# RWKV-7 stages: prep results stored from the Pool queue, and the group-norm loop of the post stage regrouped

A Trainium2 kernel in raw Bass, reviewed for correctness before it was run.

## The reference

~~~python
import math
import jax, jax.numpy as jnp
from jax import lax
import numpy as np
D_MODEL = 1024
BATCH = 1
SEQ = 2048
DEPTH = 1
RW_HEADS = 8
RW_HEAD_DIM = 64
RW_WIDTH = RW_HEADS * RW_HEAD_DIM
DECAY_LORA = 64
AAA_LORA = 64
GATE_LORA = 128
GN_EPS = 64e-5
NSA_HEADS = 8
NSA_KV_HEADS = 2
NSA_HEAD_DIM = 64
NSA_WIDTH = NSA_HEADS * NSA_HEAD_DIM
NSA_KV_WIDTH = NSA_KV_HEADS * NSA_HEAD_DIM
CMP_BLOCK = 32
CMP_STRIDE = 16
SEL_BLOCK = 64
N_SELECT = 8
WINDOW = 512
Q_BLOCK = 128
N_NSA_BRANCH = 3
FORCE_SCORE = 1e6
NEG_INF = -1e30
N_GROUPS = 4
EXPERTS_PER_GROUP = 8
N_EXPERTS = N_GROUPS * EXPERTS_PER_GROUP
TOP_K = 2
D_EXPERT = 512
ROW_BLOCK = 128
PLE_DIM = 256
NORM_EPS = 1e-6
RW_SIZES = (RW_WIDTH, RW_WIDTH, RW_WIDTH, DECAY_LORA, AAA_LORA, GATE_LORA)
REST_SIZES = (NSA_WIDTH, NSA_KV_WIDTH, NSA_KV_WIDTH, NSA_KV_WIDTH, NSA_KV_WIDTH,
              NSA_KV_WIDTH, NSA_KV_WIDTH, N_NSA_BRANCH * NSA_HEADS, D_MODEL, D_MODEL)
RW_IN = 3 * RW_WIDTH + DECAY_LORA + AAA_LORA + GATE_LORA
N_IN = RW_IN + NSA_WIDTH + 6 * NSA_KV_WIDTH + N_NSA_BRANCH * NSA_HEADS + 2 * D_MODEL
kernel_name = 'hybrid_rwkv7_nsa_hiermoe_block'
def _rmsnorm(x, g):
    xf = x.astype(jnp.float32)
    y = xf * lax.rsqrt(jnp.mean(xf * xf, axis=-1, keepdims=True) + NORM_EPS)
    return (y * g.astype(jnp.float32)).astype(x.dtype)
def _split(z, sizes):
    offs = np.cumsum(sizes)[:-1].tolist()
    return jnp.split(z, offs, axis=-1)
def _token_shift(z, mu):
    prev = jnp.pad(z, ((0, 0), (1, 0), (0, 0)))[:, :-1]
    return z + (prev - z) * mu
def _rwkv7_time_mix(zr, zk, zv, zw, za, zg, w0, w2, a0, a2, g2, k_k, k_a, r_k, ln_w, ln_b):
    B, S, _ = zr.shape
    f32 = jnp.float32
    heads = lambda t: t.reshape(B, S, RW_HEADS, RW_HEAD_DIM)
    tm = lambda t: jnp.moveaxis(t, 1, 0)
    w_raw = (w0 + jnp.tanh(zw) @ w2).astype(f32)
    decay = jnp.exp(-jnp.exp(-jax.nn.softplus(-w_raw) - 0.5))
    a = jax.nn.sigmoid((a0 + za @ a2).astype(f32))
    g = jax.nn.sigmoid(zg) @ g2
    kk = heads(zk * k_k).astype(f32)
    kk = kk / jnp.maximum(jnp.sqrt(jnp.sum(kk * kk, axis=-1, keepdims=True)), 1e-12)
    k = zk * (1 + (a - 1) * k_a)
    r_h, k_h, v_h = heads(zr).astype(f32), heads(k).astype(f32), heads(zv).astype(f32)
    a_h, w_h = heads(a), heads(decay)
    def step(state, inp):
        r_t, w_t, k_t, v_t, kk_t, a_t = inp
        sa = jnp.einsum('bhij,bhj->bhi', state, -kk_t)
        state = (state * w_t[:, :, None, :]
                 + sa[..., None] * (kk_t * a_t)[:, :, None, :]
                 + v_t[..., None] * k_t[:, :, None, :])
        return state, jnp.einsum('bhij,bhj->bhi', state, r_t)
    state0 = jnp.zeros((B, RW_HEADS, RW_HEAD_DIM, RW_HEAD_DIM), f32)
    _, o = lax.scan(step, state0, (tm(r_h), tm(w_h), tm(k_h), tm(v_h), tm(kk), tm(a_h)))
    o = jnp.moveaxis(o, 0, 1)
    mu = jnp.mean(o, axis=-1, keepdims=True)
    var = jnp.mean(jnp.square(o - mu), axis=-1, keepdims=True)
    o = ((o - mu) * lax.rsqrt(var + GN_EPS)).reshape(B, S, RW_WIDTH) * ln_w + ln_b
    bonus = jnp.sum(r_h * k_h * r_k, axis=-1, keepdims=True) * v_h
    o = (o + bonus.reshape(B, S, RW_WIDTH)) * g
    return o.astype(zr.dtype)
def _nsa(q, kc, vc, ks, vs, kw, vw, gate_logits, cmp_pos_k, cmp_pos_v,
         cmp_k_w1, cmp_k_w2, cmp_v_w1, cmp_v_w2, gate_b):
    B, S, _ = q.shape
    f32 = jnp.float32
    G, R, Dh = NSA_KV_HEADS, NSA_HEADS // NSA_KV_HEADS, NSA_HEAD_DIM
    out_dtype = q.dtype
    q = q.reshape(B, S, G, R, Dh).astype(f32) * (Dh ** -0.5)
    kv = lambda t: t.reshape(B, S, G, Dh).astype(f32)
    kc, vc, ks, vs, kw, vw = kv(kc), kv(vc), kv(ks), kv(vs), kv(kw), kv(vw)
    slopes = jnp.asarray((2.0 ** (-8.0 * np.arange(1, NSA_HEADS + 1) / NSA_HEADS))
                         .astype(np.float32).reshape(G, R))
    t_pos = jnp.arange(S)
    n_cmp = (S - CMP_BLOCK) // CMP_STRIDE + 1
    cmp_start = np.arange(n_cmp) * CMP_STRIDE
    win = cmp_start[:, None] + np.arange(CMP_BLOCK)[None, :]
    def compress(t, pos_emb, w1, w2):
        blocks = t[:, win] + pos_emb[None, None, :, None, :]
        blocks = jnp.moveaxis(blocks, 3, 2).reshape(B, n_cmp, G, CMP_BLOCK * Dh)
        return jax.nn.gelu(blocks @ w1.astype(f32)) @ w2.astype(f32)
    kcmp = compress(kc, cmp_pos_k.astype(f32), cmp_k_w1, cmp_k_w2)
    vcmp = compress(vc, cmp_pos_v.astype(f32), cmp_v_w1, cmp_v_w2)
    cmp_end = jnp.asarray(cmp_start + CMP_BLOCK - 1)
    cmp_ctr = jnp.asarray((cmp_start + 0.5 * (CMP_BLOCK - 1)).astype(np.float32))
    dist_c = t_pos.astype(f32)[:, None] - cmp_ctr[None, :]
    mask_c = cmp_end[None, :] <= t_pos[:, None]
    s_c = jnp.einsum('bqgrd,bjgd->bgrqj', q, kcmp) - slopes[..., None, None] * dist_c
    p_c = jax.nn.softmax(jnp.where(mask_c, s_c, NEG_INF), axis=-1) * mask_c
    o_cmp = jnp.einsum('bgrqj,bjgd->bqgrd', p_c, vcmp)
    n_sel = S // SEL_BLOCK
    n_pick = min(N_SELECT, n_sel)
    sel_start = np.arange(n_sel) * SEL_BLOCK
    overlap = np.clip(np.minimum(cmp_start[:, None] + CMP_BLOCK, sel_start[None, :] + SEL_BLOCK)
                      - np.maximum(cmp_start[:, None], sel_start[None, :]), 0, None) / CMP_BLOCK
    imp = jnp.einsum('bgrqj,jk->bgqk', p_c, jnp.asarray(overlap.astype(np.float32)))
    blk_t = (t_pos // SEL_BLOCK)[:, None]
    sel_blk = jnp.arange(n_sel)[None, :]
    forced = (sel_blk == 0) | (sel_blk == blk_t) | (sel_blk == blk_t - 1)
    imp = jnp.where(forced, FORCE_SCORE, jnp.where(sel_blk <= blk_t, imp, -FORCE_SCORE))
    _, sel_idx = lax.top_k(imp, n_pick)
    ks_blocks = jnp.moveaxis(ks.reshape(B, n_sel, SEL_BLOCK, G, Dh), 3, 1)
    vs_blocks = jnp.moveaxis(vs.reshape(B, n_sel, SEL_BLOCK, G, Dh), 3, 1)
    kw_pad = jnp.pad(kw, ((0, 0), (WINDOW, 0), (0, 0), (0, 0)))
    vw_pad = jnp.pad(vw, ((0, 0), (WINDOW, 0), (0, 0), (0, 0)))
    bidx = jnp.arange(B)[:, None, None, None]
    gidx = jnp.arange(G)[None, :, None, None]
    n_keys = n_pick * SEL_BLOCK
    def query_block(i):
        qs = i * Q_BLOCK
        qb = lax.dynamic_slice_in_dim(q, qs, Q_BLOCK, axis=1)
        tq = qs + jnp.arange(Q_BLOCK)
        idx = lax.dynamic_slice_in_dim(sel_idx, qs, Q_BLOCK, axis=2)
        kg = ks_blocks[bidx, gidx, idx].reshape(B, G, Q_BLOCK, n_keys, Dh)
        vg = vs_blocks[bidx, gidx, idx].reshape(B, G, Q_BLOCK, n_keys, Dh)
        kpos = (idx[..., None] * SEL_BLOCK + jnp.arange(SEL_BLOCK)).reshape(B, G, Q_BLOCK, n_keys)
        dist = (tq[None, None, :, None] - kpos)[:, :, None]
        s = (jnp.einsum('bqgrd,bgqkd->bgrqk', qb, kg)
             - slopes[None, :, :, None, None] * dist.astype(f32))
        p = jax.nn.softmax(jnp.where(dist >= 0, s, NEG_INF), axis=-1)
        o_sel = jnp.einsum('bgrqk,bgqkd->bqgrd', p, vg)
        kwb = lax.dynamic_slice_in_dim(kw_pad, qs, Q_BLOCK + WINDOW, axis=1)
        vwb = lax.dynamic_slice_in_dim(vw_pad, qs, Q_BLOCK + WINDOW, axis=1)
        kp = qs - WINDOW + jnp.arange(Q_BLOCK + WINDOW)
        dw = tq[:, None] - kp[None, :]
        mw = (dw >= 0) & (dw < WINDOW) & (kp[None, :] >= 0)
        sw = jnp.einsum('bqgrd,bkgd->bgrqk', qb, kwb) - slopes[..., None, None] * dw.astype(f32)
        pw = jax.nn.softmax(jnp.where(mw, sw, NEG_INF), axis=-1)
        o_win = jnp.einsum('bgrqk,bkgd->bqgrd', pw, vwb)
        return o_sel, o_win
    o_sel, o_win = lax.map(query_block, jnp.arange(S // Q_BLOCK))
    o_sel = jnp.moveaxis(o_sel, 0, 1).reshape(B, S, G, R, Dh)
    o_win = jnp.moveaxis(o_win, 0, 1).reshape(B, S, G, R, Dh)
    gate = jax.nn.sigmoid((gate_logits + gate_b).astype(f32)).reshape(B, S, G, R, N_NSA_BRANCH)
    o = gate[..., 0:1] * o_cmp + gate[..., 1:2] * o_sel + gate[..., 2:3] * o_win
    return o.reshape(B, S, NSA_WIDTH).astype(out_dtype)
def _hier_moe(h, w_group, b_group, w_router, b_router, w_gate_up, w_down):
    B, S, D = h.shape
    T = B * S
    A = T * TOP_K
    f32 = jnp.float32
    hf = h.reshape(T, D)
    g_logits = (hf @ w_group).astype(f32) + b_group
    g_sel = jnp.argmax(g_logits, axis=-1)
    p_group = jnp.take_along_axis(jax.nn.softmax(g_logits, axis=-1), g_sel[:, None], axis=1)
    e_logits = ((hf @ w_router).astype(f32) + b_router).reshape(T, N_GROUPS, EXPERTS_PER_GROUP)
    e_logits = jnp.take_along_axis(e_logits, g_sel[:, None, None], axis=1)[:, 0]
    top_p, top_i = lax.top_k(jax.nn.softmax(e_logits, axis=-1), TOP_K)
    gate = p_group * top_p / jnp.sum(top_p, axis=-1, keepdims=True)
    expert = g_sel[:, None] * EXPERTS_PER_GROUP + top_i
    e_flat = expert.reshape(A)
    order = jnp.argsort(e_flat)
    e_sorted = e_flat[order]
    tok_sorted = order // TOP_K
    counts = jnp.bincount(e_flat, length=N_EXPERTS)
    starts = jnp.cumsum(counts) - counts
    padded = (counts + ROW_BLOCK - 1) // ROW_BLOCK * ROW_BLOCK
    pends = jnp.cumsum(padded)
    dest = (pends - padded)[e_sorted] + jnp.arange(A) - starts[e_sorted]
    n_rows = A + N_EXPERTS * ROW_BLOCK
    n_blk = n_rows // ROW_BLOCK
    rows = jnp.zeros((n_rows, D), h.dtype).at[dest].set(hf[tok_sorted])
    blk_expert = jnp.minimum(jnp.searchsorted(pends, jnp.arange(n_blk) * ROW_BLOCK, side='right'),
                             N_EXPERTS - 1)
    def expert_block(args):
        xb, e = args
        gate_h, up_h = jnp.split(xb @ w_gate_up[e], 2, axis=-1)
        return (jax.nn.silu(gate_h) * up_h) @ w_down[e]
    out_rows = lax.map(expert_block, (rows.reshape(n_blk, ROW_BLOCK, D), blk_expert)).reshape(n_rows, D)
    contrib = out_rows[dest].astype(f32) * gate.reshape(A)[order][:, None]
    y = jax.ops.segment_sum(contrib, tok_sorted, num_segments=T)
    return y.astype(h.dtype).reshape(B, S, D)
def setup_inputs(seed: int = 0) -> dict:
    key = jax.random.key(seed)
    keys = iter(jax.random.split(key, 48))
    f32 = jnp.float32
    nrm = lambda shape, scale: jax.random.normal(next(keys), shape, f32) * scale
    gain = lambda shape: 1.0 + nrm(shape, 0.05)
    L, Dh = DEPTH, NSA_HEAD_DIM
    return {
        'x': nrm((BATCH, SEQ, D_MODEL), 1.0),
        'p': nrm((DEPTH, BATCH, SEQ, PLE_DIM), 1.0),
        'g_mix': gain((L, D_MODEL)),
        'w_in': nrm((L, D_MODEL, N_IN), D_MODEL ** -0.5),
        'mu_shift': jax.random.uniform(next(keys), (L, RW_IN), f32, 0.1, 0.9),
        'rw_w0': jax.random.uniform(next(keys), (L, RW_WIDTH), f32, -6.0, 1.0),
        'rw_w2': nrm((L, DECAY_LORA, RW_WIDTH), 0.1 * DECAY_LORA ** -0.5),
        'rw_a0': nrm((L, RW_WIDTH), 0.1),
        'rw_a2': nrm((L, AAA_LORA, RW_WIDTH), 0.3 * AAA_LORA ** -0.5),
        'rw_g2': nrm((L, GATE_LORA, RW_WIDTH), GATE_LORA ** -0.5),
        'rw_k_k': 0.85 + nrm((L, RW_WIDTH), 0.05),
        'rw_k_a': 1.0 + nrm((L, RW_WIDTH), 0.05),
        'rw_r_k': nrm((L, RW_HEADS, RW_HEAD_DIM), 0.1),
        'rw_ln_w': gain((L, RW_WIDTH)),
        'rw_ln_b': nrm((L, RW_WIDTH), 0.02),
        'cmp_pos_k': nrm((L, CMP_BLOCK, Dh), 0.1),
        'cmp_pos_v': nrm((L, CMP_BLOCK, Dh), 0.1),
        'cmp_k_w1': nrm((L, CMP_BLOCK * Dh, Dh), (CMP_BLOCK * Dh) ** -0.5),
        'cmp_k_w2': nrm((L, Dh, Dh), Dh ** -0.5),
        'cmp_v_w1': nrm((L, CMP_BLOCK * Dh, Dh), (CMP_BLOCK * Dh) ** -0.5),
        'cmp_v_w2': nrm((L, Dh, Dh), Dh ** -0.5),
        'nsa_gate_b': nrm((L, N_NSA_BRANCH * NSA_HEADS), 0.1),
        'w_up_rwkv': nrm((L, RW_WIDTH, D_MODEL), RW_WIDTH ** -0.5),
        'w_up_nsa': nrm((L, NSA_WIDTH, D_MODEL), NSA_WIDTH ** -0.5),
        'w_out': nrm((L, D_MODEL, D_MODEL), D_MODEL ** -0.5),
        'g_ffn': gain((L, D_MODEL)),
        'w_group': nrm((L, D_MODEL, N_GROUPS), D_MODEL ** -0.5),
        'b_group': nrm((L, N_GROUPS), 0.01),
        'w_router': nrm((L, D_MODEL, N_EXPERTS), D_MODEL ** -0.5),
        'b_router': nrm((L, N_EXPERTS), 0.01),
        'w_exp_gate_up': nrm((L, N_EXPERTS, D_MODEL, 2 * D_EXPERT), D_MODEL ** -0.5),
        'w_exp_down': nrm((L, N_EXPERTS, D_EXPERT, D_MODEL), D_EXPERT ** -0.5),
        'w_ple_proj': nrm((L, PLE_DIM, D_MODEL), PLE_DIM ** -0.5),
        'g_ple_norm': gain((L, D_MODEL)),
        'g_ple_gate_in': gain((L, D_MODEL)),
        'w_ple_gate': nrm((L, D_MODEL, D_MODEL), D_MODEL ** -0.5),
        'g_final': gain((D_MODEL,)),
    }
def reference(x, p, g_mix, w_in, mu_shift, rw_w0, rw_w2, rw_a0, rw_a2, rw_g2, rw_k_k, rw_k_a,
              rw_r_k, rw_ln_w, rw_ln_b, cmp_pos_k, cmp_pos_v, cmp_k_w1, cmp_k_w2, cmp_v_w1,
              cmp_v_w2, nsa_gate_b, w_up_rwkv, w_up_nsa, w_out, g_ffn, w_group, b_group,
              w_router, b_router, w_exp_gate_up, w_exp_down, w_ple_proj, g_ple_norm,
              g_ple_gate_in, w_ple_gate, g_final):
    for i in range(DEPTH):
        h = _rmsnorm(x, g_mix[i])
        z = h @ w_in[i]
        zr, zk, zv, zw, za, zg = _split(_token_shift(z[..., :RW_IN], mu_shift[i]), RW_SIZES)
        zq, zkc, zvc, zks, zvs, zkw, zvw, zgate, zmr, zmn = _split(z[..., RW_IN:], REST_SIZES)
        y_rw = _rwkv7_time_mix(zr, zk, zv, zw, za, zg, rw_w0[i], rw_w2[i], rw_a0[i], rw_a2[i],
                               rw_g2[i], rw_k_k[i], rw_k_a[i], rw_r_k[i], rw_ln_w[i], rw_ln_b[i])
        y_nsa = _nsa(zq, zkc, zvc, zks, zvs, zkw, zvw, zgate, cmp_pos_k[i], cmp_pos_v[i],
                     cmp_k_w1[i], cmp_k_w2[i], cmp_v_w1[i], cmp_v_w2[i], nsa_gate_b[i])
        mixed = (jax.nn.sigmoid(zmr) * (y_rw @ w_up_rwkv[i])
                 + jax.nn.sigmoid(zmn) * (y_nsa @ w_up_nsa[i]))
        x = x + mixed @ w_out[i]
        x = x + _hier_moe(_rmsnorm(x, g_ffn[i]), w_group[i], b_group[i], w_router[i],
                          b_router[i], w_exp_gate_up[i], w_exp_down[i])
        e = _rmsnorm(p[i] @ w_ple_proj[i], g_ple_norm[i])
        x = x + jax.nn.sigmoid(_rmsnorm(x, g_ple_gate_in[i]) @ w_ple_gate[i]) * e
    return _rmsnorm(x, g_final)
_drawn_inputs = setup_inputs
def setup_inputs(seed=0):
    import zlib
    import numpy as np
    out = dict(_drawn_inputs(seed))
    spreads = {}
    factors = {'rw_w2': 21.576,
     'rw_a0': 3.059,
     'rw_ln_b': 6.035,
     'cmp_pos_k': 8.0,
     'nsa_gate_b': 4.96,
     'b_group': 4.328,
     'b_router': 4.374,
     'g_ple_gate_in': 6.561}
    for name, (base, spread) in spreads.items():
        noise = np.random.default_rng([zlib.crc32(name.encode()), seed]).standard_normal(out[name].shape)
        drawn = base * np.exp(spread * noise) if base else spread * noise
        out[name] = __import__('jax').numpy.asarray(drawn.astype(out[name].dtype))
    for name, factor in factors.items():
        out[name] = (out[name] * factor).astype(out[name].dtype)
    return out
~~~

## The kernel before

This version passed the check below.

Parts that the change does not touch are left out, as marked.

~~~python
from contextlib import ExitStack
import math
import numpy as np
import concourse.bass as bass
from concourse import mybir
F32 = mybir.dt.float32
F32R = mybir.dt.float32r
I32 = mybir.dt.int32
ALU = mybir.AluOpType
ACT = mybir.ActivationFunctionType
AX = mybir.AxisListType
P = 128
D = 1024
S = 2048
DC = D // P
NT = S // P
NB = S // 512
HD = 64
RW_HEADS, RW_W = 8, 512
LORA, GATE_LORA = 64, 128
GN_EPS = 64e-5
NORM_EPS = 1e-6
RW_IN = 3 * RW_W + 2 * LORA + GATE_LORA
NSA_HEADS, KV_HEADS = 8, 2
Q_PER_KV = NSA_HEADS // KV_HEADS
NSA_W = 512
N_IN = RW_IN + NSA_W + 6 * KV_HEADS * HD + 3 * NSA_HEADS + 2 * D
GATE_ROW = RW_IN + NSA_W + 6 * KV_HEADS * HD
N_GATE = 3 * NSA_HEADS
MERGE_COL = GATE_ROW + N_GATE
NEG = -1e30
FORCE = 1e6
DECAY_SCALE = math.exp(-0.5)
ROW_R, ROW_K, ROW_V = 0, RW_W, 2 * RW_W
ROW_W, ROW_A, ROW_G = 3 * RW_W, 3 * RW_W + LORA, 3 * RW_W + 2 * LORA
ROW_Q = RW_IN
ROW_KC, ROW_VC, ROW_KS, ROW_VS, ROW_KW, ROW_VW = (RW_IN + NSA_W + 128 * n for n in range(6))
ROW_MERGE = GATE_ROW
Z_ROWS = ROW_MERGE + 2 * D
# ... lines 40 to 57 left out
class Stage:
    def __init__(self, nc, ctx, name):
        self.nc, self.ctx, self.name, self.numbers = nc, ctx, name, []
    def sb(self, name, shape, dt=F32):
        return self.ctx.enter_context(self.nc.sbuf_tensor(f"{self.name}_{name}", shape, dt))
    def ps(self, name, shape, dt=F32):
        return self.ctx.enter_context(self.nc.psum_tensor(f"{self.name}_{name}", shape, dt))
    def sem(self, name):
        sem = self.ctx.enter_context(self.nc.semaphore(f"{self.name}_{name}"))
        self.numbers.append(sem.num)
        return sem
    def lasting_sem(self, name, whole):
        return whole.enter_context(self.nc.semaphore(f"{self.name}_{name}"))
# ... lines 71 to 81 left out
    def block(self):
        self.ctx.callback(self.zero)
        return self.ctx.enter_context(self.nc.Block())
def steady(eng, Z):
    eng.sem_inc(Z["passed"], 1)
def split(v, whole, high, rest):
    v.link(v.eng.tensor_copy(high.bitcast(F32R), whole))
    return v.eng.tensor_tensor(rest.bitcast(F32R), whole, high, ALU.subtract)
def products(pe, dst, lhsT, rhs, start, stop):
    one = lambda a, b, first, last: pe.matmul(dst, a.bitcast(F32R), b.bitcast(F32R), start=first, stop=last)
# ... lines 92 to 101 left out
def stage_project(nc, A, Z):
    outer = ExitStack()
    with outer:
        keep = Stage(nc, outer, "pr")
        hT, hT_r = keep.sb("hT", [P, DC, S]), keep.sb("hT_r", [P, DC, S])
        with ExitStack() as ctx:
# ... lines 108 to 143 left out
            def _(dve):
# ... lines 145 to 148 left out
                with dve.Fori(0, NT // 2) as i:
# ... lines 150 to 162 left out
                    for k in range(2):
# ... lines 164 to 173 left out
                        dve.sem_inc(taken, 1)
                        steady(dve, Z)
                        v.mark(split(v, hw[:, k, :, :], hT[:, :, at], hT_r[:, :, at]))
                    v.end(NT // 2)
# ... lines 178 to 188 left out
        with ExitStack() as ctx:
# ... lines 190 to 192 left out
            acc = st.ps("acc", [P, 2, NB, 512])
            w_in, z_out = st.sems("w_in", 2), [st.lasting_sem(f"z_out{k}", Z["whole"]) for k in range(2)]
            w_free, made, half_a, half_v, w_ok, steps = (
                st.sem(n) for n in ("w_free", "made", "half_a", "half_v", "w_ok", "steps"))
            n_lead = GATE_ROW // P
            n_all = Z_ROWS // P
            W = A["w_in"][0].rearrange("(c p) n -> p c n", p=P)
# ... lines 200 to 271 left out
                                acc[0:N_GATE, 0, 2:4, :]).then_inc(half_v, 1)
            @block.gpsimd
            def _(pool):
                with pool.Fori(0, n_all // 2) as i:
                    for k in range(2):
                        pool.wait_ge(half_a, 2 * i + k + 3)
                        pool.wait_ge(half_v, 2 * i + k + 3)
                        pool.dma_start(Z["z"][bass.ds((2 * i + k) * P, P), :], zs[:, k, :]).then_inc(z_out[k], 16)
                pool.wait_ge(half_a, n_all + 3)
                pool.wait_ge(half_v, n_all + 3)
                pool.dma_start(Z["gate"], zs[0:N_GATE, 0, :]).then_inc(z_out[0], 16)
                pool.wait_ge(z_out[0], (n_all // 2 + 1) * 16)
                pool.wait_ge(z_out[1], n_all // 2 * 16)
CH = P
NCH = S // CH
PAIRS = RW_W // P
def stage_rwkv_prep(nc, A, Z):
    with ExitStack() as ctx:
        st = Stage(nc, ctx, "rp")
        z3 = [st.sb(f"z{n}", [P, 1 + S]) for n in range(3)]
        dif = st.sb("dif", [P, S])
        zk, tw, zas, sg = (st.sb(n, [P, S]) for n in ("zk", "tw", "zas", "sg"))
        lw, cum, cm, aa, e1, e2 = (st.sb(n, [P, S]) for n in ("lw", "cum", "cm", "aa", "e1", "e2"))
        kk, sq = st.sb("kk", [P, S]), st.sb("sq", [P, S])
        ar = st.sb("ar", [P, NCH, 2, CH])
        bt, kt, vt = (st.sb(n, [P, S]) for n in ("bt", "kt", "vt"))
        go = sq
        same = st.sb("same", [P, P])
        reset = st.sb("reset", [P, S])
        dec = st.sb("dec", [P, 2, NCH])
        wl = st.sb("wl", [P, 3, P])
        mu = st.sb("mu", [P, RW_IN // P])
        mu_l = st.sb("mu_l", [HD, 2])
        par = st.sb("par", [P, 5, PAIRS])
        psW, psA = st.ps("psW", [P, NB, 512]), st.ps("psA", [P, NB, 512])
        lora_in, par_in, loads, z_used, w_used = (
            st.sem(n) for n in ("lora_in", "par_in", "loads", "z_used", "w_used"))
        init, lora_ok, lora_act, made, acts, vec = (
            st.sem(n) for n in ("init", "lora_ok", "lora_act", "made", "acts", "vec"))
        kk0_ok, rk_ok, cm_ok, out_ok, stored, act_self = (
            st.sem(n) for n in ("kk0_ok", "rk_ok", "cm_ok", "out_ok", "stored", "act_self"))
        bon_ok, small, g_free = st.sem("bon_ok"), st.sem("small"), st.sem("g_free")
        MADE, ACTS, STORES = 5, 9, 6
        W0, A0, K_K, K_A, R_K = range(5)
        z, Zc = Z["z"], lambda row: Z["z"][bass.ds(row, P), :]
        block = st.block()
        @block.sync
        def _(sync):
            sync.wait_ge(init, 4)
            sync.dma_start(z3[0][0:LORA, 1:1 + S], z[ROW_W:ROW_W + LORA, :]).then_inc(lora_in, 16)
            sync.dma_start(z3[1][0:LORA, 1:1 + S], z[ROW_A:ROW_A + LORA, :]).then_inc(lora_in, 16)
            sync.dma_start(z3[2][:, 1:1 + S], z[ROW_G:ROW_G + P, :]).then_inc(lora_in, 16)
            sync.dma_start(mu[:, :], cols(A["mu_shift"][0], RW_IN // P)).then_inc(par_in, 16)
            sync.dma_start(mu_l[:, :], A["mu_shift"][0][ROW_W:ROW_G].rearrange("(c p) -> p c", c=2)).then_inc(par_in, 16)
            for n, name in enumerate(("rw_w0", "rw_a0", "rw_k_k", "rw_k_a")):
                sync.dma_start(par[:, n, :], cols(A[name][0], PAIRS)).then_inc(par_in, 16)
            sync.dma_start(par[:, R_K, :], cols(A["rw_r_k"][0].rearrange("h d -> (h d)"), PAIRS)).then_inc(par_in, 16)
            with sync.Fori(0, PAIRS) as i:
                sync.wait_ge(z_used, i + 1)
                for n, row in enumerate((ROW_R, ROW_K, ROW_V)):
                    sync.dma_start(z3[n][:, 1:1 + S], Zc(i * P + row)).then_inc(loads, 16)
                sync.wait_ge(w_used, i + 1)
                steady(sync, Z)
                sync.dma_start(wl[0:LORA, 0, :], A["rw_w2"][0][:, bass.ds(i * P, P)]).then_inc(loads, 16)
                sync.dma_start(wl[0:LORA, 1, :], A["rw_a2"][0][:, bass.ds(i * P, P)]).then_inc(loads, 16)
                sync.dma_start(wl[:, 2, :], A["rw_g2"][0][:, bass.ds(i * P, P)]).then_inc(loads, 16)
                sync.wait_ge(out_ok, i + 1)
                steady(sync, Z)
                sync.dma_start(Z["rar"][bass.ds(i * P, P), :, :, :], ar[:, :, :, :]).then_inc(stored, 16)
                sync.dma_start(Z["rb"][bass.ds(i * P, P), :], bt[:, :]).then_inc(stored, 16)
                sync.dma_start(Z["rk"][bass.ds(i * P, P), :], kt[:, :]).then_inc(stored, 16)
                sync.dma_start(Z["rv"][bass.ds(i * P, P), :], vt[:, :]).then_inc(stored, 16)
                sync.dma_start(Z["rdec"][bass.ds(i * P, P), :, :], dec[:, :, :]).then_inc(stored, 16)
                sync.dma_start(Z["rbonus"][bass.ds(i * P, P), :], dif[:, :]).then_inc(stored, 16)
                sync.wait_ge(stored, (i + 1) * 16 * STORES)
                steady(sync, Z)
            sync.wait_ge(g_free, PAIRS * 16)
        @block.gpsimd
        def _(pool):
            for t in z3:
                pool.memset(t[:, 0:1], 0.0).then_inc(init, 1)
            pool.memset(reset[:, :], 1.0).then_inc(small, 1)
            pool.wait_ge(small, 1)
            pool.memset(reset[:, :].rearrange("p (c t) -> p c t", t=CH)[:, :, 0:1], 0.0).then_inc(init, 1)
            pool.memset(same[:, :], 0.0).then_inc(small, 1)
            pool.wait_ge(small, 2)
            pool.memset(same[0:HD, 0:HD], 1.0).then_inc(init, 1)
            pool.memset(same[HD:P, HD:P], 1.0).then_inc(init, 1)
        @block.tensor
        def _(pe):
            def product(dst, lhsT, rhs, k):
                for n in range(NB):
                    ins = pe.matmul(dst[:, n, :], lhsT, rhs[0:k, n * 512:(n + 1) * 512], start=True, stop=True)
                ins.then_inc(made, 1)
            pe.sem_inc(w_used, 1)
            pe.wait_ge(init, 6)
            pe.wait_ge(lora_act, 2)
            pe.wait_ge(lora_ok, 3)
            with pe.Fori(0, PAIRS) as i:
                pe.wait_ge(loads, (i + 1) * 96)
                pe.wait_ge(bon_ok, i)
                product(psW, wl[0:LORA, 0, :], tw, LORA)
                product(psA, wl[0:LORA, 1, :], zas, LORA)
                pe.wait_ge(acts, i * ACTS + 1)
                product(psW, wl[:, 2, :], sg, P)
                pe.wait_ge(acts, i * ACTS + 4)
                product(psA, same[:, :], sq, P)
                pe.wait_ge(made, i * MADE + 4)
                pe.sem_inc(w_used, 1)
                pe.wait_ge(rk_ok, i + 1)
                product(psW, same[:, :], cum, P)
        @block.scalar
        def _(act):
            a = Chain(act, acts)
            act.wait_ge(lora_ok, 1)
            act.activation(tw[0:LORA, :], tw[0:LORA, :], ACT.Tanh).then_inc(lora_act, 1)
            act.wait_ge(lora_ok, 3)
            act.activation(sg[:, :], sg[:, :], ACT.Sigmoid).then_inc(lora_act, 1)
            banks = lambda t: t[:, :].rearrange("p (n t) -> p n t", n=NB)
            with act.Fori(0, PAIRS) as i:
                a.loop(i, ACTS)
                act.wait_ge(made, i * MADE + 1)
                a.mark(act.activation(banks(lw), psW[:, :, :], ACT.Sigmoid, bias=par[:, W0, bass.ds(i, 1)]))
                act.wait_ge(made, i * MADE + 2)
                a.mark(act.activation(banks(aa), psA[:, :, :], ACT.Sigmoid, bias=par[:, A0, bass.ds(i, 1)]))
                act.wait_ge(made, i * MADE + 3)
                act.wait_ge(g_free, i * 16)
                a.link(act.copy(banks(go), psW[:, :, :]))
                act.dma_start(Z["rg"][bass.ds(i * P, P), :], go[:, :]).then_inc(g_free, 16)
                act.wait_ge(kk0_ok, i + 1)
                act.wait_ge(g_free, (i + 1) * 16)
                a.mark(act.activation(sq[:, :], kk[:, :], ACT.Square))
                act.wait_ge(made, i * MADE + 4)
                a.link(act.activation(banks(e1), psA[:, :, :], ACT.Sqrt))
                act.wait_ge(cm_ok, i + 1)
                a.mark(act.activation(e1[:, :], cm[:, :], ACT.Exp))
                a.mark(act.activation(e2[:, :], cm[:, :], ACT.Exp, scale=-1.0))
                a.mark(act.activation(lw[:, :], lw[:, :], ACT.Exp))
                act.activation(dec[:, 0, :], dec[:, 0, :], ACT.Exp)
                a.mark(act.activation(dec[:, 1, :], dec[:, 1, :], ACT.Exp))
                a.end(PAIRS)
        @block.vector
        def _(dve):
            v = Chain(dve, vec)
            def shift(out, src, m, n=P):
                v.link(dve.tensor_tensor(dif[0:n, :], src[0:n, 0:S], src[0:n, 1:1 + S], ALU.subtract))
                v.link(dve.scalar_tensor_tensor(out=out[0:n, :], in0=dif[0:n, :], scalar=m,
                                                in1=src[0:n, 1:1 + S], op0=ALU.mult, op1=ALU.add))
            dve.wait_ge(init, 6)
# ... lines 421 to 428 left out
            chunks = lambda t: t[:, :].rearrange("p (c t) -> p c t", t=CH)
            with dve.Fori(0, PAIRS) as i:
                v.loop(i, 20)
                dve.wait_ge(loads, (i + 1) * 96)
                dve.wait_ge(stored, i * 16 * STORES)
                shift(cum, z3[0], mu[:, bass.ds(i, 1)])
                shift(zk, z3[1], mu[:, bass.ds(i + PAIRS, 1)])
                shift(vt, z3[2], mu[:, bass.ds(i + 2 * PAIRS, 1)])
                v.link(dve.tensor_copy(ar[:, :, 1, :], chunks(cum)))
                dve.sem_inc(z_used, 1)
                v.link(dve.tensor_scalar(kk[:, :], zk[:, :], par[:, K_K, bass.ds(i, 1)], None, ALU.mult))
                dve.sem_inc(kk0_ok, 1)
                dve.wait_ge(acts, i * ACTS + 1)
                v.link(dve.tensor_scalar(lw[:, :], lw[:, :], -DECAY_SCALE, None, ALU.mult))
                v.link(dve.tensor_tensor_scan(cum[:, :], reset[:, :], lw[:, :], 0.0, ALU.mult, ALU.add))
                mid = chunks(cum)[:, :, CH // 2 - 1:CH // 2]
                v.link(dve.tensor_tensor(chunks(cm), chunks(cum), mid.to_broadcast([P, NCH, CH]), ALU.subtract))
                dve.tensor_copy(dec[:, 0, :].rearrange("p (c o) -> p c o", o=1), mid)
                dve.tensor_copy(dec[:, 1, :].rearrange("p (c o) -> p c o", o=1), chunks(cm)[:, :, CH - 1:CH])
                v.link(dve.tensor_tensor(lw[:, :], cm[:, :], lw[:, :], ALU.subtract))
                dve.wait_ge(acts, i * ACTS + 5)
                v.link(dve.tensor_scalar(dif[:, :], e1[:, :], 1e-12, None, ALU.max))
                dve.sem_inc(cm_ok, 1)
                v.link(dve.reciprocal(dif[:, :], dif[:, :]))
                v.link(dve.tensor_tensor(kk[:, :], kk[:, :], dif[:, :], ALU.mult))
                dve.wait_ge(acts, i * ACTS + 2)
                v.link(dve.tensor_scalar(dif[:, :], aa[:, :], -1.0, par[:, K_A, bass.ds(i, 1)], ALU.add, ALU.mult))
                v.link(dve.scalar_tensor_tensor(out=zk[:, :], in0=dif[:, :], scalar=1.0, in1=zk[:, :],
                                                op0=ALU.add, op1=ALU.mult))
                v.link(dve.scalar_tensor_tensor(out=chunks(cum), in0=ar[:, :, 1, :], scalar=par[:, R_K, bass.ds(i, 1)],
                                                in1=chunks(zk), op0=ALU.mult, op1=ALU.mult))
                dve.wait_ge(acts, i * ACTS + 3)
                dve.sem_inc(rk_ok, 1)
                v.mark(dve.tensor_tensor(aa[:, :], kk[:, :], aa[:, :], ALU.mult))
                dve.wait_ge(acts, i * ACTS + 9)
                v.wait()
                dve.tensor_tensor(bt[:, :], aa[:, :], e2[:, :], ALU.mult)
                dve.tensor_tensor(kt[:, :], zk[:, :], e2[:, :], ALU.mult)
                dve.scalar_tensor_tensor(out=ar[:, :, 0, :], in0=chunks(kk), scalar=-1.0, in1=chunks(lw),
                                         op0=ALU.mult, op1=ALU.mult)
                dve.tensor_tensor(ar[:, :, 1, :], ar[:, :, 1, :], chunks(e1), ALU.mult)
                dve.wait_ge(made, (i + 1) * MADE)
                v.link(dve.tensor_tensor(dif[:, :].rearrange("p (n t) -> p n t", n=NB), psW[:, :, :],
                                         vt[:, :].rearrange("p (n t) -> p n t", n=NB), ALU.mult))
                dve.sem_inc(bon_ok, 1)
                dve.sem_inc(out_ok, 1)
                v.end(PAIRS)
LEVELS = 7
def stage_rwkv_scan(nc, A, Z):
    H, HG = RW_HEADS, 4
    with ExitStack() as ctx:
        st = Stage(nc, ctx, "rs")
        ar = st.sb("ar", [HD, 2, H, 2, CH])
        bkv = st.sb("bkv", [HD, 2, 3, H, CH])
        tok = st.sb("tok", [P, 3, H, HD])
        M = st.sb("M", [P, H, 4, CH])
        Lm = st.sb("Lm", [P, 2, HG, CH])
        X = st.sb("X", [P, 2, HG, CH])
# ... lines 487 to 490 left out
        o = st.sb("o", [HD, H, CH])
        dec = st.sb("dec", [HD, H, 2, NCH])
        ident = st.sb("ident", [P, P])
        row, col, row_s, col_s = (st.sb(n, [P, P], I32) for n in ("row", "col", "row_s", "col_s"))
# ... lines 495 to 498 left out
        XB, DB, EB, SCORE, WB, UB, OB, SB = (0, 1), (2, 3), (4, 5), (3, 4, 5), 6, 7, (0, 1), 2
# ... lines 500 to 510 left out
        def _(sync):
            sync.dma_start(dec[:, :, :, :], Z["rdec"].rearrange("(h d) a c -> d h a c", h=H)).then_inc(dec_in, 16)
            with sync.Fori(0, NCH // 2) as i:
                for k in range(2):
                    c = 2 * i + k
                    sync.wait_ge(ld_used, c + 1)
                    for h2 in range(2):
                        sync.dma_start(ar[:, k, 4 * h2:4 * h2 + 4, :, :],
                                       Z["rar"].rearrange("(h d) c a t -> d h c a t", h=H)[:, 4 * h2:4 * h2 + 4, bass.ds(c, 1), :, :]
                                       .rearrange("d h c a t -> d h (c a t)")).then_inc(loads[k], 16)
                    for n, name in enumerate(("rb", "rk", "rv")):
                        sync.dma_start(bkv[:, k, n, :, :], heads(Z[name])[:, :, bass.ds(c * CH, CH)]).then_inc(loads[k], 16)
        @block.gpsimd
# ... lines 524 to 542 left out
        def _(pe):
            pe.sem_inc(ld_used, 2)
            pe.wait_ge(id_ok, 2)
            with pe.Fori(0, NCH // 2) as i:
                for k in range(2):
# ... lines 548 to 550 left out
                    pe.wait_ge(s_ok, c + 1)
                    steady(pe, Z)
                    for n in range(3):
                        for h in range(H):
                            ins = pe.transpose(bank[:, n, h * HD:(h + 1) * HD], bkv[:, k, n, h, :], ident[0:HD, 0:HD])
                        ins.then_inc(turned, 1)
                    for h in range(H):
                        if h >= 3:
                            pe.wait_ge(m_ok, 8 * c + h - 2)
                        b = SCORE[h % 3]
                        arh = ar[:, k, h, :, :].rearrange("d a t -> d (a t)")
                        pe.matmul(bank[:, b, 0:2 * CH], bkv[:, k, 0, h, :], arh, start=True, stop=True)
                        pe.matmul(bank[:, b, 2 * CH:4 * CH], bkv[:, k, 1, h, :], arh, start=True, stop=True).then_inc(scored, 1)
# ... lines 564 to 595 left out
                    for h in range(H):
                        pe.matmul(bank[:, WB, h * HD:(h + 1) * HD], ar[:, k, h, 0, :], mid[:, h, :], start=True, stop=False)
                        ins = pe.matmul(bank[:, WB, h * HD:(h + 1) * HD], M[:, h, 2, :], tok[:, 2, h, :],
                                        start=False, stop=True)
# ... lines 600 to 612 left out
                    for h in range(H):
                        dst = bank[0:HD, OB[h // HG], (h % HG) * CH:(h % HG + 1) * CH]
                        pe.matmul(dst, mid[:, h, :], ar[:, k, h, 1, :], start=True, stop=False)
                        pe.matmul(dst, U[:, h, :], M[:, h, 1, :], start=False, stop=False)
                        ins = pe.matmul(dst, tok[:, 2, h, :], M[:, h, 3, :], start=False, stop=True)
# ... lines 618 to 643 left out
        def _(dve):
# ... lines 645 to 664 left out
            with dve.Fori(0, NCH // 2) as i:
                for k in range(2):
# ... lines 667 to 669 left out
                    dve.tensor_tensor(mid[:, :, :], state[:, :, :],
                                      dec[:, :, 0, bass.ds(c, 1)].to_broadcast([HD, H, HD]), ALU.mult).then_inc(mid_ok, 1)
                    for h in range(H):
                        dve.wait_ge(scored, 8 * c + h + 1)
# ... lines 674 to 696 left out
                    dve.tensor_tensor(state[:, :, :], state[:, :, :],
                                      dec[:, :, 1, bass.ds(c, 1)].to_broadcast([HD, H, HD]), ALU.mult).then_inc(s_ok, 1)
def stage_rwkv_post(nc, A, Z):
    with ExitStack() as ctx:
# ... lines 701 to 704 left out
        eps = st.sb("eps", [P, 1])
        par = st.sb("par", [P, 2, PAIRS])
        mean, var = st.ps("mean", [P, NB, 512]), st.ps("var", [P, NB, 512])
        loads, stored = st.sems("loads", 2), st.sems("stored", 2)
        init, par_in, mean_made, var_made, centred, squared, rooted, y_ok, steps = (
            st.sem(n) for n in ("init", "par_in", "mean_made", "var_made", "centred", "squared", "rooted", "y_ok", "steps"))
        block = st.block()
        rows = lambda t, c: t[bass.ds(c * P, P), :]
        banks = lambda t: t.rearrange("p (n t) -> p n t", n=NB)
        @block.sync
        def _(sync):
            for n, name in enumerate(("rw_ln_w", "rw_ln_b")):
                sync.dma_start(par[:, n, :], cols(A[name][0], PAIRS)).then_inc(par_in, 16)
            with sync.Fori(0, PAIRS // 2) as i:
                for k in range(2):
                    sync.wait_ge(stored[k], i * 16)
                    for t, name in ((o, "ro"), (bonus, "rbonus"), (g, "rg")):
                        sync.dma_start(t[:, k, :], rows(Z[name], 2 * i + k)).then_inc(loads[k], 16)
        @block.gpsimd
        def _(pool):
            pool.memset(average[:, :], 0.0).then_inc(init, 1)
            pool.wait_ge(init, 1)
            pool.memset(average[0:HD, 0:HD], 1.0 / HD).then_inc(init, 1)
            pool.memset(average[HD:P, HD:P], 1.0 / HD).then_inc(init, 1)
            pool.wait_ge(init, 3)
            pool.memset(eps[:, :], GN_EPS).then_inc(init, 1)
            with pool.Fori(0, PAIRS // 2) as i:
                for k in range(2):
                    pool.wait_ge(y_ok, 2 * i + k + 1)
                    pool.dma_start(rows(Z["yr"], 2 * i + k), o[:, k, :]).then_inc(stored[k], 16)
            for k in range(2):
                pool.wait_ge(stored[k], PAIRS // 2 * 16)
        @block.tensor
        def _(pe):
            pe.wait_ge(init, 4)
            with pe.Fori(0, PAIRS // 2) as i:
                for k in range(2):
                    pe.wait_ge(loads[k], (i + 1) * 48)
                    pe.wait_ge(centred, 2 * i + k)
                    for n in range(NB):
                        ins = pe.matmul(mean[:, n, :], average[:, :], o[:, k, n * 512:(n + 1) * 512], start=True, stop=True)
                    ins.then_inc(mean_made, 1)
                    pe.wait_ge(squared, 2 * i + k + 1)
                    pe.wait_ge(rooted, 2 * i + k)
                    for n in range(NB):
                        ins = pe.matmul(var[:, n, :], average[:, :], sq[:, n * 512:(n + 1) * 512], start=True, stop=True)
                    ins.then_inc(var_made, 1)
        @block.scalar
        def _(act):
            act.wait_ge(init, 4)
            with act.Fori(0, PAIRS // 2) as i:
                for k in range(2):
                    act.wait_ge(centred, 2 * i + k + 1)
                    act.wait_ge(var_made, 2 * i + k)
                    act.activation(sq[:, :], o[:, k, :], ACT.Square).then_inc(squared, 1)
                    act.wait_ge(var_made, 2 * i + k + 1)
                    act.activation(banks(sd[:, k, :]), var[:, :, :], ACT.Sqrt, bias=eps[:, 0:1]).then_inc(rooted, 1)
        @block.vector
        def _(dve):
            v = Chain(dve, steps)
            dve.wait_ge(par_in, 32)
            with dve.Fori(0, PAIRS // 2) as i:
                v.loop(i, 8)
                for k in range(2):
                    dve.wait_ge(mean_made, 2 * i + k + 1)
                    dve.tensor_tensor(banks(o[:, k, :]), banks(o[:, k, :]), mean[:, :, :], ALU.subtract).then_inc(centred, 1)
                    dve.wait_ge(rooted, 2 * i + k + 1)
                    v.link(dve.reciprocal(sd[:, k, :], sd[:, k, :]))
                    v.link(dve.tensor_tensor(o[:, k, :], o[:, k, :], sd[:, k, :], ALU.mult))
                    v.link(dve.tensor_scalar(o[:, k, :], o[:, k, :], par[:, 0, bass.ds(2 * i + k, 1)],
                                             par[:, 1, bass.ds(2 * i + k, 1)], ALU.mult, ALU.add))
                    v.link(dve.tensor_tensor(o[:, k, :], o[:, k, :], bonus[:, k, :], ALU.add))
                    dve.tensor_tensor(o[:, k, :], o[:, k, :], g[:, k, :], ALU.mult).then_inc(y_ok, 1)
                v.end(PAIRS // 2)
CMP_BLOCK, CMP_STRIDE, SEL_BLOCK, N_SELECT, WINDOW = 32, 16, 64, 8, 512
N_CMP = (S - CMP_BLOCK) // CMP_STRIDE + 1
N_SEL = S // SEL_BLOCK
LOWEST = -3e38
STEPS = 58
SLOPES = [2.0 ** (-8.0 * (h + 1) / NSA_HEADS) for h in range(NSA_HEADS)]
def stage_nsa(nc, A, Z):
    G, R = KV_HEADS, Q_PER_KV
    outer = ExitStack()
    with outer:
        kp = Stage(nc, outer, "at")
        ks_t = kp.sb("ks_t", [P, S])
        kw_t = kp.sb("kw_t", [P, WINDOW + S + P])
        vs = kp.sb("vs", [P, NT, P])
        vw = kp.sb("vw", [P, WINDOW // P + NT, P])
        kcmp = kp.sb("kcmp", [P, P])
        vcmp = kp.sb("vcmp", [P, G, HD])
        ident = kp.sb("ident", [P, P])
        with ExitStack() as ctx:
            st = Stage(nc, ctx, "cp")
            kv = st.sb("kv", [HD, 2, G, S])
            w1 = st.sb("w1", [HD, 2, CMP_BLOCK, HD])
            w2_k = st.sb("w2_k", [HD, G, P])
            w2_v = st.sb("w2_v", [HD, HD])
            pos = st.sb("pos", [HD, 2, CMP_BLOCK])
            pos_p = st.sb("pos_p", [HD, 2])
            hid = st.sb("hid", [HD, 2, G, N_CMP])
            v_raw = st.sb("v_raw", [P, 2, S])
            acc = st.ps("acc", [P, 2, 512])
            out = st.ps("out", [P, 512])
            tp = st.ps("tp", [P, 4, 512])
            in_k, in_v, in_w, id_ok, hid_made, pos_ok, hid_ok, out_made, out_ok, turned, tok_ok, zeros, w2_clear = (
                st.sem(n) for n in ("in_k", "in_v", "in_w", "id_ok", "hid_made", "pos_ok", "hid_ok", "out_made",
                                    "out_ok", "turned", "tok_ok", "zeros", "w2_clear"))
            block = st.block()
            @block.sync
# ... lines 815 to 875 left out
            def _(dve):
# ... lines 877 to 880 left out
                dve.wait_ge(out_made, 1)
                dve.tensor_copy(kcmp[:, 0:N_CMP], out[:, 0:N_CMP]).then_inc(out_ok, 1)
                for g in range(G):
                    dve.tensor_copy(vcmp[0:N_CMP, g, :], out[0:N_CMP, (2 + g) * P:(2 + g) * P + HD]).then_inc(out_ok, 1)
                dve.wait_ge(out_ok, 3)
        with ExitStack() as ctx:
            st = Stage(nc, ctx, "aq")
            WK = WINDOW + P
            WB = WK // P
# ... lines 890 to 928 left out
            UNITS = 2 * G
            FRONT = 3
            MISC = 2 + G * FRONT
# ... lines 932 to 965 left out
            def _(sync):
                sync.dma_start(gate_b[:, :], A["nsa_gate_b"][0].partition_broadcast(P)).then_inc(small_in, 16)
                def load_q(t, at):
                    sync.wait_ge(q_used, t + 1)
                    steady(sync, Z)
                    for g in range(G):
                        rows = Z["z"][ROW_Q + g * R * HD:ROW_Q + (g + 1) * R * HD, :].rearrange("(h d) s -> d h s", d=HD)
                        sync.dma_start(q_raw[g * HD:(g + 1) * HD, :, :], rows[:, :, at]).then_inc(q_in, 16)
                with sync.Fori(0, NT) as t:
                    load_q(t, bass.ds(t * P, P))
                    sync.wait_ge(g_used, t + 1)
                    steady(sync, Z)
                    sync.dma_start(g_raw[:, :], Z["gate"][:, bass.ds(t * P, P)]).then_inc(g_in, 16)
                load_q(NT, slice(0, P))
            @block.gpsimd
            def _(pool):
# ... lines 982 to 1016 left out
                with pool.Fori(0, NT) as t:
                    pool.wait_ge(win_used, t)
                    steady(pool, Z)
                    pool.tensor_copy(vwin[:, :, :], vw[:, bass.ds(t, WB), :]).then_inc(win_ok, 1)
            @block.tensor
            def _(pe):
# ... lines 1023 to 1042 left out
                def turn_back(j, t):
                    pe.wait_ge(ot_ok, UNITS * t + j + 1)
                    pe.wait_ge(back_read, UNITS * t + j)
                    steady(pe, Z)
                    for h in range(R):
                        ins = pe.transpose(back[:, h * HD:(h + 1) * HD], oT[:, h, :], ident[0:HD, 0:HD])
# ... lines 1049 to 1062 left out
                for grp in range(NT // 4):
                    with pe.Fori(0, 4) as tau:
                        T = Tile(grp, tau)
# ... lines 1066 to 1113 left out
            def _(act):
# ... lines 1115 to 1142 left out
                for grp in range(NT // 4):
                    with act.Fori(0, 4) as tau:
                        T = Tile(grp, tau)
# ... lines 1146 to 1172 left out
            def _(dve):
# ... lines 1174 to 1284 left out
                for grp in range(NT // 4):
                    keys = 512 * (grp + 1)
                    with dve.Fori(0, 4) as tau:
                        v.loop(tau, STEPS + (grp == 0))
                        T = Tile(grp, tau)
# ... lines 1290 to 1328 left out
def stage_mix(nc, A, Z):
    with ExitStack() as ctx:
        st = Stage(nc, ctx, "mx")
        YC = RW_W // P
        TW = 256
# ... lines 1334 to 1369 left out
        TB = TW // P
        N_BLOCKS = S // TW
        @block.sync
        def _(sync):
            with sync.Fori(0, N_BLOCKS // 2) as i:
                for k in range(2):
# ... lines 1376 to 1380 left out
                    for t in range(TB):
                        sync.wait_ge(stored[t], b * 16)
                        sync.dma_start(res[:, t, :], A["x"][0][bass.ds((b * TB + t) * P, P), :]).then_inc(res_in[t], 16)
        @block.tensor
        def _(pe):
            with pe.Fori(0, N_BLOCKS // 2) as i:
                for k in range(2):
# ... lines 1388 to 1398 left out
                    for t in range(TB):
                        pe.wait_ge(out_ok, b * TB + t - 1 if t else b * TB)
                        own = slice(t * P, (t + 1) * P)
                        for n in range(2):
# ... lines 1403 to 1424 left out
        def _(dve):
# ... lines 1426 to 1430 left out
            def pair(i, last):
                for k in range(2):
# ... lines 1433 to 1445 left out
                    for t in range(TB):
                        dve.wait_ge(out_made, b * TB + t + 1)
                        dve.wait_ge(res_in[t], (b + 1) * 16)
                        dve.tensor_tensor(res[:, t, :].rearrange("p (n c) -> p n c", n=2), outs[:, t, :, :],
                                          res[:, t, :].rearrange("p (n c) -> p n c", n=2), ALU.add).then_inc(out_ok, 1)
            with dve.Fori(0, N_BLOCKS // 2 - 1) as i:
                v.loop(i, 2 * (3 * DC + 1))
# ... lines 1453 to 1456 left out
        def _(pool):
            with pool.Fori(0, N_BLOCKS) as b:
                for k in range(TB):
                    pool.wait_ge(out_ok, TB * b + k + 1)
                    pool.dma_start(Z["x1"][bass.ds((TB * b + k) * P, P), :], res[:, k, :]).then_inc(stored[k], 16)
            for k in range(TB):
                pool.wait_ge(stored[k], N_BLOCKS * 16)
N_GROUPS, PER_GROUP = 4, 8
N_EXPERTS = N_GROUPS * PER_GROUP
D_EXPERT = 512
MAX_BLOCKS = 2 * S // P + N_EXPERTS
N_LOGITS = N_GROUPS + N_EXPERTS
FINAL = N_EXPERTS + 2
# ... lines 1470 to 1685 left out
def stage_experts(nc, A, Z, keep):
    ends = keep["ends"]
    with ExitStack() as ctx:
        st = Stage(nc, ctx, "ex")
        FC = D_EXPERT // P
        PART = DC * D_EXPERT
# ... lines 1692 to 1711 left out
        GATE, UP, DOWN = range(3)
        READY = 3
# ... lines 1714 to 1734 left out
        def _(sync):
            WGU = A["w_exp_gate_up"][0].rearrange("e (c p) n -> e p c n", p=P)
            WD = A["w_exp_down"][0].rearrange("e (c p) n -> e p c n", p=P)
# ... lines 1738 to 1772 left out
        def _(pe):
            pair = lambda t, c, at: (t[:, 0, c, at], t[:, 1, c, at])
            ALL = slice(0, P)
# ... lines 1776 to 1903 left out
PLE = 256
def stage_final(nc, A, Z, keep):
    dest, weight = keep["dest"], keep["weight"]
    with ExitStack() as ctx:
        st = Stage(nc, ctx, "fi")
        PC = PLE // P
        HC = DC // 2
# ... lines 1911 to 1938 left out
        MIX, EMB, OUT = range(3)
# ... lines 1940 to 2061 left out
        def _(dve):
# ... lines 2063 to 2092 left out
            def embedding(t, k):
                mean_square(EMB, t)
                dve.scalar_tensor_tensor(out=halves(e[:, k, :]), in0=eps[:, :, :], scalar=stat[:, EMB, 3:4],
                                         in1=halves(g_e[:, :]), op0=ALU.mult, op1=ALU.mult).then_inc(e_ok, 1)
            def output(t, k, stored):
                dve.wait_ge(sig_ok, t + 1)
                dve.wait_ge(e_ok, t + 1)
# ... lines 2100 to 2103 left out
                mean_square(OUT, t)
                dve.wait_ge(y_out[k], stored * 16)
                dve.scalar_tensor_tensor(out=out_t[:, k, :], in0=x[:, k, :], scalar=stat[:, OUT, 3:4], in1=g_y[:, :],
                                         op0=ALU.mult, op1=ALU.mult).then_inc(y_ok, 1)
# ... lines 2108 to 2134 left out
_IN_NAMES = ["x", "p", "g_mix", "w_in", "mu_shift", "rw_w0", "rw_w2", "rw_a0", "rw_a2", "rw_g2", "rw_k_k", "rw_k_a",
# ... lines 2136 to 2138 left out
_SCRATCH = {
# ... lines 2140 to 2145 left out
def build_program(nc, A, out):
    Z = {n: nc.dram_tensor(f"s_{n}", shape, dt).ap() for n, (shape, dt) in _SCRATCH.items()}
    Z["y"] = out
    with ExitStack() as whole, nc.semaphore("passed") as passed, \
# ... lines 2150 to 2158 left out
def kernel(**inputs):
# ... lines 2160 to 2163 left out
    for name in _IN_NAMES:
        a = np.ascontiguousarray(inputs[name])
        arrays[f"in_{name}"] = a
        A[name] = nc.dram_tensor(f"in_{name}", a.shape, mybir.dt.from_np(a.dtype), kind="ExternalInput").ap()
    out = nc.dram_tensor("out_y", (1, S, D), F32, kind="ExternalOutput").ap()
# ... lines 2169 to 2172 left out
~~~

## The change

In `stage_rwkv_prep` the six result stores of each head pair move from the sync queue to the gpsimd queue. The sync engine can then fetch the next pair's rows and LoRA weights while the current pair is still being computed and written out. In `stage_rwkv_post` the tensor and vector loops are each split in two, so that both buffers' means are made and subtracted before the variance work starts. This keeps the engines from idling on each other's round trips. `stored` becomes a lasting semaphore, as `z_out` already is in the projection stage, and an unused semaphore is dropped.

~~~diff
--- before.py
+++ after.py
@@ -307,10 +307,11 @@
         lora_in, par_in, loads, z_used, w_used = (
             st.sem(n) for n in ("lora_in", "par_in", "loads", "z_used", "w_used"))
         init, lora_ok, lora_act, made, acts, vec = (
             st.sem(n) for n in ("init", "lora_ok", "lora_act", "made", "acts", "vec"))
-        kk0_ok, rk_ok, cm_ok, out_ok, stored, act_self = (
-            st.sem(n) for n in ("kk0_ok", "rk_ok", "cm_ok", "out_ok", "stored", "act_self"))
+        kk0_ok, rk_ok, cm_ok, out_ok = (
+            st.sem(n) for n in ("kk0_ok", "rk_ok", "cm_ok", "out_ok"))
+        stored = st.lasting_sem("stored", Z["whole"])
         bon_ok, small, g_free = st.sem("bon_ok"), st.sem("small"), st.sem("g_free")
         MADE, ACTS, STORES = 5, 9, 6
         W0, A0, K_K, K_A, R_K = range(5)
         z, Zc = Z["z"], lambda row: Z["z"][bass.ds(row, P), :]
@@ -334,18 +335,8 @@
                 steady(sync, Z)
                 sync.dma_start(wl[0:LORA, 0, :], A["rw_w2"][0][:, bass.ds(i * P, P)]).then_inc(loads, 16)
                 sync.dma_start(wl[0:LORA, 1, :], A["rw_a2"][0][:, bass.ds(i * P, P)]).then_inc(loads, 16)
                 sync.dma_start(wl[:, 2, :], A["rw_g2"][0][:, bass.ds(i * P, P)]).then_inc(loads, 16)
-                sync.wait_ge(out_ok, i + 1)
-                steady(sync, Z)
-                sync.dma_start(Z["rar"][bass.ds(i * P, P), :, :, :], ar[:, :, :, :]).then_inc(stored, 16)
-                sync.dma_start(Z["rb"][bass.ds(i * P, P), :], bt[:, :]).then_inc(stored, 16)
-                sync.dma_start(Z["rk"][bass.ds(i * P, P), :], kt[:, :]).then_inc(stored, 16)
-                sync.dma_start(Z["rv"][bass.ds(i * P, P), :], vt[:, :]).then_inc(stored, 16)
-                sync.dma_start(Z["rdec"][bass.ds(i * P, P), :, :], dec[:, :, :]).then_inc(stored, 16)
-                sync.dma_start(Z["rbonus"][bass.ds(i * P, P), :], dif[:, :]).then_inc(stored, 16)
-                sync.wait_ge(stored, (i + 1) * 16 * STORES)
-                steady(sync, Z)
             sync.wait_ge(g_free, PAIRS * 16)
         @block.gpsimd
         def _(pool):
             for t in z3:
@@ -356,8 +347,19 @@
             pool.memset(same[:, :], 0.0).then_inc(small, 1)
             pool.wait_ge(small, 2)
             pool.memset(same[0:HD, 0:HD], 1.0).then_inc(init, 1)
             pool.memset(same[HD:P, HD:P], 1.0).then_inc(init, 1)
+            with pool.Fori(0, PAIRS) as i:
+                pool.wait_ge(out_ok, i + 1)
+                steady(pool, Z)
+                pool.dma_start(Z["rar"][bass.ds(i * P, P), :, :, :], ar[:, :, :, :]).then_inc(stored, 16)
+                pool.dma_start(Z["rb"][bass.ds(i * P, P), :], bt[:, :]).then_inc(stored, 16)
+                pool.dma_start(Z["rk"][bass.ds(i * P, P), :], kt[:, :]).then_inc(stored, 16)
+                pool.dma_start(Z["rv"][bass.ds(i * P, P), :], vt[:, :]).then_inc(stored, 16)
+                pool.dma_start(Z["rdec"][bass.ds(i * P, P), :, :], dec[:, :, :]).then_inc(stored, 16)
+                pool.dma_start(Z["rbonus"][bass.ds(i * P, P), :], dif[:, :]).then_inc(stored, 16)
+                pool.wait_ge(stored, (i + 1) * 16 * STORES)
+                steady(pool, Z)
         @block.tensor
         def _(pe):
             def product(dst, lhsT, rhs, k):
                 for n in range(NB):
@@ -743,8 +745,9 @@
                     pe.wait_ge(centred, 2 * i + k)
                     for n in range(NB):
                         ins = pe.matmul(mean[:, n, :], average[:, :], o[:, k, n * 512:(n + 1) * 512], start=True, stop=True)
                     ins.then_inc(mean_made, 1)
+                for k in range(2):
                     pe.wait_ge(squared, 2 * i + k + 1)
                     pe.wait_ge(rooted, 2 * i + k)
                     for n in range(NB):
                         ins = pe.matmul(var[:, n, :], average[:, :], sq[:, n * 512:(n + 1) * 512], start=True, stop=True)
@@ -767,8 +770,9 @@
                 v.loop(i, 8)
                 for k in range(2):
                     dve.wait_ge(mean_made, 2 * i + k + 1)
                     dve.tensor_tensor(banks(o[:, k, :]), banks(o[:, k, :]), mean[:, :, :], ALU.subtract).then_inc(centred, 1)
+                for k in range(2):
                     dve.wait_ge(rooted, 2 * i + k + 1)
                     v.link(dve.reciprocal(sd[:, k, :], sd[:, k, :]))
                     v.link(dve.tensor_tensor(o[:, k, :], o[:, k, :], sd[:, k, :], ALU.mult))
                     v.link(dve.tensor_scalar(o[:, k, :], o[:, k, :], par[:, 0, bass.ds(2 * i + k, 1)],
~~~

## The check

The check is the build for the chip, then a run in the instruction-level simulator with its race detector on. The run must end, and the outputs must be finite and agree with the reference within bounds. The ways it can end:

A. it passes
B. a data race: two accesses to the same memory (SBUF, PSUM or DRAM) that nothing orders, a PSUM bank conflict among them
C. a semaphore race: a wait that different increments can meet, or an increment or clear that is not ordered with a wait and can change what the wait sees
D. deadlock or hang: instructions wait on each other for ever, whether the build finds the cycle, the simulator stops, or the run times out
E. NaN or inf turns up in an output or on the way
F. wrong values: finite, but they differ from the reference by more than the check allows
G. a read of memory that was never written or still holds another tile's data, or an access out of bounds
H. the build refuses the kernel: no space, an operand or instruction that the hardware rules do not allow, or a check of the builder such as low-precision accumulation
I. the chip stops the program with an error

## The review, before the run

The main risk is the order that the old sync loop gave for free. Its last wait, `sync.wait_ge(stored, (i + 1) * 16 * STORES)`, held every load of trip i+1 until trip i was stored. Each hazard it covered now needs its own edge.

**z3.** Sync reloads it after `sync.wait_ge(z_used, i + 1)`. Only DVE's `shift` calls read it, and each is linked. `dve.sem_inc(z_used, 1)` follows the linked `tensor_copy(ar[:, :, 1, :], chunks(cum))`. Trip 0 needs one increment from the prelude, which is not shown; the old version needed it too. Safe.

**wl.** PE gives one `w_used` up front and one per trip after `pe.wait_ge(made, i * MADE + 4)`, when all `wl` products are done. Safe.

**loads.** There are six DMAs, 96 per trip. Sync can now start trip i+1's z loads before PE has passed `pe.wait_ge(loads, (i + 1) * 96)`. Those DMAs follow `z_used`, which DVE raises only after its own wait for (i+1)*96. All of trip i's increments therefore precede any of trip i+1's, and none of the later ones can stand in for an earlier one. This is the least trusted place, because PE's wait itself is no longer ordered before the later increments. It is still sound for a monotone count.

**ar, bt, kt, vt, dec, dif.** Pool reads them after `pool.wait_ge(out_ok, i + 1)`. DVE overwrites them only after `dve.wait_ge(stored, i * 16 * STORES)`. ACT's `dec` exponentials follow `cm_ok`, which follows that DVE wait. Safe.

**stored.** It gains 96 per trip and reaches 384. Pool waits for each full 96 before the next batch, so no two batches share the count. The last wait completes before the block ends, so the next stage's sync loads of `rar`, `rb` and the rest are ordered as those of `Z["z"]` were. A lasting semaphore is not in `numbers`, so `zero` does not list it. `z_out` sets the precedent.

**PSUM in prep.** PE can reach trip i+1 sooner.
- `psW` is guarded by `pe.wait_ge(bon_ok, i)`, raised after DVE's linked bonus product.
- `psA` was last read by ACT's Sqrt, number 5 of 9. DVE waits for number 9 before `bon_ok`, so the same edge covers it.

**ACT running ahead.** `lw`, `aa`, `e1` and `e2` are rewritten after `made` of the next trip, which is behind `bon_ok`. DVE's reads of them come earlier in its queue. `sq`/`go` is held by `made` and `g_free`. None of these is a source of the Pool stores.

**Deadlock in prep.** Trip i's loads need `z_used` and `w_used` from trip i-1, and neither depends on trip i. Pool needs only `out_ok`. There is no cycle.

**Post, one trip.**
- Mean 0 needs `centred` 2i, and DVE then raises it to 2i+1.
- Mean 1 needs 2i+1, and DVE then raises it to 2i+2.
- ACT squares buffer 0, PE makes var 0 and ACT takes its root, so `rooted` is 2i+1.
- ACT squares buffer 1 behind `var_made` 2i+1, and PE makes var 1 behind `rooted` 2i+1.

Every wait is met. DVE may raise `centred` twice before ACT looks, but one in-order engine does the raising. The scan's `scored` already runs ahead in this way.

**Post buffers.**
- `mean` is rewritten only after the previous `centred`, and `var` only after the previous `rooted`.
- The single `sq` is rewritten after `var_made` 2i+k.
- `sd[:, k, :]` of the next trip waits on a `centred` that follows DVE's earlier reads.
- `o`, `bonus` and `g` are refilled after `stored[k]`, which follows `y_ok`.
- DVE's second loop writes `o[:, k, :]` after `rooted`, so ACT's read is finished.
- The chain count is still four links times two, equal to `v.loop(i, 8)`.

**Build and numerics.** The visible ACT block does not use `act_self`. The store shapes and dtypes are unchanged and need no cast. The arithmetic on each element is the same. `ar` is 16 KiB per partition, an ordinary copy for the Pool queue.

Chances: A 83%, B 4%, C 5%, D 3%, E 0.5%, F 1%, G 1%, H 2%, I 0.5%.

Forecast: A

## The result

The version passed the check.

## Which parts matter

Each of these was run through the same check:

- the change without its part at lines 311 to 312 (from `kk0_ok, rk_ok, cm_ok, out_ok, stored, act_self = (`) of the kernel before: failed with a semaphore race ("SemaphoreRace: Pool (I-13991) drains, which waits for semaphore $138 ex_x_in to reach 1184, the software DGE's count for the DMAs it queued on it, but the semaphore is at 800 after being decremented or cleared without a dma_reset: on hardware Pool is still waiting (dma_reset the semaphore before clearing it).")
- the change without its part at lines 338 to 347 (from `sync.wait_ge(out_ok, i + 1)`) of the kernel before: failed with a data race ("RaceCondition: Single-core race (core 0) / WRITE(s_rar) without proper synchronization with prior op WRITE(s_rar) that updates rp_stored to 16, but this WRITE only waited on rp_stored >= 0. Both are SDMA packets (numbered per (queue, engine) ring, over the whole run, in the order their producers registered them): prior is packets on HWDGE queue of SP (qSPDynamicHW) engines 0,1,2,3,4,5,6,7,8,9,10,11,12,13,14,15 (#74 on engine 0); current is packets on SWDGE queue 0 (qPoolDynamic) engines 0,1,2,3,4,5,6,7,8,9,10,11,12,13,14,15 (#41 on engine 0): different D")
- the change without its part at lines 360 to 360 (from `@block.tensor`) of the kernel before: deadlocked ("DeadlockException: Deadlock detected! / simulate(): machine quiescent with 22 timeline(s) still parked — deadlock: /   core 0 I-1021: parked on SemWait { wait: SyncWait { sync_type: semaphore, id: 138, ant_name: Some("rp_stored"), wait_mode: sem_ge_reg, wait_value: None, wait_reg: Some("DVE_tmp_1018") }, receive_overhead_ns: 7 }")

## Why

The version passed. Three runs with one part left out pin down the prep half; the post half was never run in parts.

**The kind of `stored`.** This is the point the review left unexplained. `sem()` appends to `self.numbers`, and `block()` registers `self.ctx.callback(self.zero)`. `lasting_sem` enters the semaphore in `whole` and lists nothing.

The run that kept `stored` in the `st.sem` list failed far away, at `ex_x_in`. The software DGE's count for semaphore 138 called for 1184 while the semaphore stood at 800. The gap is 384, which is four trips of `16 * STORES` = 96, exactly what prep's stores add. So a number that Pool DMAs had raised was cleared and used again, and the software DGE's count kept the old 384. `stored = st.lasting_sem("stored", Z["whole"])` keeps the number out of that clearing and reuse. In the old version the stores were on the sync queue, and a plain semaphore was enough.

**One set of stores.** With the sync stores left in as well, the simulator reported two unordered writes of `s_rar`, one on the SP queue and one on the Pool queue. Both loops start on the same `out_ok` value, so nothing orders one against the other. A shared `stored` would also count 192 per trip against waits of 96.

**Someone must raise `stored`.** In code order, trip 0 of the DVE loop meets `dve.wait_ge(stored, i * 16 * STORES)` with value 0 and passes. It ends with `dve.sem_inc(out_ok, 1)`. In trip 1 the same wait asks for 96. Only Pool's six stores, after `pool.wait_ge(out_ok, i + 1)`, can supply that. Without the Pool loop the run deadlocked on `rp_stored`, on a register of DVE.

**Edges that replace the old sync wait.** Sync no longer stops for `stored`, so its loads for the next pair run early.
- `z3` is held by `sync.wait_ge(z_used, i + 1)`, raised after the linked copy into `ar`.
- `wl` is held by `w_used`, raised after `pe.wait_ge(made, i * MADE + 4)`.
- The stored buffers are held by DVE's `stored` wait.
- Raising `z_used` before the shifts would let a load overwrite rows still being read (not run).
- Pool's last `pool.wait_ge(stored, (i + 1) * 16 * STORES)` keeps Pool in its loop until 384, so the stores of `rar` and the rest have landed before Pool leaves it. The first message shows that a Pool drain also waits for the DMAs Pool queued; whether such a drain would hold the scan stage back without this wait was not run.

**Post.** Before, DVE raised `centred` for buffer 1 only after waiting on `rooted` for buffer 0, so `sq` was already free when ACT squared buffer 1. Now `centred` can reach 2i+2 before the first variance product. ACT's own order still protects the single `sq`: ACT passes `act.wait_ge(var_made, 2 * i + k + 1)` before the Sqrt of one buffer and reaches the Square of the next buffer after that. `act.wait_ge(var_made, 2 * i + k)` asks for a value that ACT has already waited for, before the change and after it. `mean` is held by `pe.wait_ge(centred, 2 * i + k)` and `var` by `pe.wait_ge(rooted, 2 * i + k)`. The link count stays at eight per trip.

**Not settled.** The body of `zero` is not printed. The post stage's own `stored` comes from `st.sems` and is also raised by Pool DMAs, yet the version passes. No run shows why that one does not need to be lasting. No run separates the two post splits.

## On a chip

The pass does not show that the move gains time: the Trainium skill's SBUF page says a DMA issued from GpSimd cannot have its descriptors written while VectorE holds the shared port in a two-port mode, and prep's fp32 `tensor_scalar` and `tensor_copy` calls on VectorE are of the kinds that can enter such a mode. The skill's page on debugging hangs also names too many descriptors on the Pool queue as a cause of hangs, and no run above measures that load on a chip.

## The review in hindsight

The forecast was right. What decided it was going through each hazard that the old `sync.wait_ge(stored, (i + 1) * 16 * STORES)` had covered and naming a new edge for it, together with the trip-by-trip count of the post loops.

One flaw is real. On the change of semaphore kind the review wrote only "A lasting semaphore is not in `numbers`, so `zero` does not list it. `z_out` sets the precedent." It treated this as harmless bookkeeping and did not say why the move to Pool required it. The first left-out run shows that it is essential: the plain form fails with a semaphore race at `ex_x_in`. The printed code gave a hint, since `z_out` in the projection stage is also raised by `pool.dma_start` and is also lasting.

The review instead named the `loads` count in prep as the place of least trust. The full version passed with that count as written, while a left-out run failed on the kind of `stored`.

## What to carry to other kernels

When DMAs move from a hardware queue to the Pool queue, check the lifetime of their semaphore as well as the waits: the software DGE keeps its own count, and clearing and reusing the number can fail in a much later stage. A gap between the expected and actual value that equals one stage's total of increments points to a likely earlier owner. Move the issuing code whole, because a second copy races and a missing one leaves the consumer's wait unmet.
